# A change to a kernel

A Trainium2 kernel in Tile. Each change is traced through the code before it is run; then its result is given, and at the end why.

## The inputs

From the reference program:

~~~python
D_MODEL = 1024
BATCH = 1
SEQ = 256
DEPTH = 1
MEM_LEN = 256
HEAD_DIM = 64
LRU_WIDTH = D_MODEL // 2
LRU_BLOCKS = 8
LRU_BLOCK_W = LRU_WIDTH // LRU_BLOCKS
CONV_W = 4
LRU_C = 8.0
MOBA_HEADS = 4
MOBA_WIDTH = MOBA_HEADS * HEAD_DIM
MOBA_BLOCK = 256
MOBA_TOPK = 3
Q_CHUNK = 128
MEM_HEADS = 4
MEM_WIDTH = MEM_HEADS * HEAD_DIM
MIX_WIDTH = LRU_WIDTH + MOBA_WIDTH + MEM_WIDTH
IN_WIDTH = 2 * LRU_WIDTH + 3 * MOBA_WIDTH + MEM_WIDTH
D_FF = ((8 * D_MODEL // 3 + 127) // 128) * 128
NORM_EPS = 1e-6
kernel_name = "hymba_rglru_moba_memxattn_macaron"
_drawn_inputs = setup_inputs
def setup_inputs(seed: int = 0) -> dict:
    key = jax.random.key(seed)
    ks = jax.random.split(key, 24)
    def normal(k, shape, scale):
        return jax.random.normal(k, shape, jnp.float32) * scale
    def gain(k, n):
        return 1.0 + 0.02 * jax.random.normal(k, (DEPTH, n), jnp.float32)
    u = jax.random.uniform(ks[12], (DEPTH, LRU_WIDTH), jnp.float32, minval=0.9, maxval=0.999)
    a0 = u ** (1.0 / LRU_C)
    lam = jnp.log(a0) - jnp.log1p(-a0)
    return {
        "x": normal(ks[0], (BATCH, SEQ, D_MODEL), 1.0),
        "mem": normal(ks[1], (BATCH, MEM_LEN, D_MODEL), 1.0),
        "ffn1_norm": gain(ks[2], D_MODEL),
        "ffn1_w_in": normal(ks[3], (DEPTH, D_MODEL, 2 * D_FF), D_MODEL ** -0.5),
        "ffn1_w_out": normal(ks[4], (DEPTH, D_FF, D_MODEL), D_FF ** -0.5),
        "mix_norm": gain(ks[5], D_MODEL),
        "mem_norm": gain(ks[6], D_MODEL),
        "w_in": normal(ks[7], (DEPTH, D_MODEL, IN_WIDTH), D_MODEL ** -0.5),
        "lru_conv_w": normal(ks[8], (DEPTH, CONV_W, LRU_WIDTH), CONV_W ** -0.5),
        "lru_conv_b": normal(ks[9], (DEPTH, LRU_WIDTH), 0.01),
        "lru_a_w": normal(ks[10], (DEPTH, LRU_BLOCKS, LRU_BLOCK_W, LRU_BLOCK_W), LRU_BLOCK_W ** -0.5),
        "lru_a_b": normal(ks[11], (DEPTH, LRU_BLOCKS, LRU_BLOCK_W), 0.01),
        "lru_x_w": normal(ks[13], (DEPTH, LRU_BLOCKS, LRU_BLOCK_W, LRU_BLOCK_W), LRU_BLOCK_W ** -0.5),
        "lru_x_b": normal(ks[14], (DEPTH, LRU_BLOCKS, LRU_BLOCK_W), 0.01),
        "lru_lambda": lam,
        "moba_q_norm": gain(ks[15], HEAD_DIM),
        "moba_k_norm": gain(ks[16], HEAD_DIM),
        "mem_w_kv": normal(ks[17], (DEPTH, D_MODEL, 2 * MEM_WIDTH), D_MODEL ** -0.5),
        "mem_q_norm": gain(ks[18], HEAD_DIM),
        "mem_k_norm": gain(ks[19], HEAD_DIM),
        "w_out": normal(ks[20], (DEPTH, MIX_WIDTH, D_MODEL), MIX_WIDTH ** -0.5),
        "ffn2_norm": gain(ks[21], D_MODEL),
        "ffn2_w_in": normal(ks[22], (DEPTH, D_MODEL, 2 * D_FF), D_MODEL ** -0.5),
        "ffn2_w_out": normal(ks[23], (DEPTH, D_FF, D_MODEL), D_FF ** -0.5),
    }
def setup_inputs(seed=0):
    import zlib
    import numpy as np
    out = dict(_drawn_inputs(seed))
    spreads = {}
    factors = {'ffn1_norm': 6.277,
     'mix_norm': 6.405,
     'mem_norm': 8.0,
     'lru_conv_b': 9.424,
     'lru_a_b': 64.0,
     'lru_x_b': 55.219,
     'moba_q_norm': 8.0,
     'moba_k_norm': 8.0,
     'mem_q_norm': 8.0,
     'mem_k_norm': 8.0,
     'ffn2_norm': 21.656}
    for name, (base, spread) in spreads.items():
        noise = np.random.default_rng([zlib.crc32(name.encode()), seed]).standard_normal(out[name].shape)
        drawn = base * np.exp(spread * noise) if base else spread * noise
        out[name] = __import__('jax').numpy.asarray(drawn.astype(out[name].dtype))
    for name, factor in factors.items():
        out[name] = (out[name] * factor).astype(out[name].dtype)
    return out
~~~

## The kernel

This version passes the check below. Parts that the changes do not touch are left out, as marked.

~~~python
from contextlib import ExitStack, contextmanager
import concourse.bass as bass
import concourse.tile as tile
from concourse import mybir
from concourse._compat import with_exitstack
from concourse.masks import make_identity
F32 = mybir.dt.float32
F32R = mybir.dt.float32r
I32 = mybir.dt.int32
AF = mybir.ActivationFunctionType
OP = mybir.AluOpType
AX = mybir.AxisListType
P = 128
D = 1024
SEQ = 256
NT = SEQ // P
KT = D // P
DFF = 2816
FC = 256
NFC = DFF // FC
HD = 64
NH = 4
LRU = 512
CT = LRU // P
EPS = 1e-6
NEG = -1e30
RAW_BUFS = 3
HOOKS = (0, 6, 9)
# ... lines 29 to 41 stand in the diff
@with_exitstack
def hymba_layer(ctx, tc, x, mem, ffn1_norm, ffn1_w_in, ffn1_w_out, mix_norm, mem_norm, w_in,
                lru_conv_w, lru_conv_b, lru_a_w, lru_a_b, lru_x_w, lru_x_b, lru_lambda,
                moba_q_norm, moba_k_norm, mem_w_kv, mem_q_norm, mem_k_norm, w_out,
                ffn2_norm, ffn2_w_in, ffn2_w_out, out):
    nc = tc.nc
    pool = lambda name, bufs=1, **kw: ctx.enter_context(tc.tile_pool(name=name, bufs=bufs, **kw))
    cst = pool("cst")
# ... lines 50 to 53 left out
    hlp = pool("hl", HL_BUFS)
# ... lines 55 to 57 left out
    big = pool("big", 6)
    ps_h = pool("ps_h", 2, space=bass.MemoryType.PSUM)
    ps_t = pool("ps_t", 2, space=bass.MemoryType.PSUM)
    ps_o = pool("ps_o", 4, space=bass.MemoryType.PSUM)
    mm = nc.tensor.matmul
# ... lines 63 to 65 left out
    @contextmanager
    def in_order():
        traced = nc.cur_bb.bb.instructions
        at = len(traced)
        yield
        last = {}
        for i in traced[at:]:
            if i.engine in last:
# ... lines 74 to 90 stand in the diff
            self.tiles, self.loads, self.raw = tiles, loads, None
        def load(self, part=None):
            if self.raw is None:
                self.raw = rawp.tile([P, 2048], F32, name="raw")
                self.todo = self.loads(self.raw)
            n = len(self.todo) if part is None else part
            for dst, src in self.todo[:n]:
                nc.sync.dma_start(dst, src)
            self.todo = self.todo[n:]
        def halve(self, i, ways=1, pool_ways=()):
            raw = self.raw[:, i * 1024:(i + 1) * 1024]
            hi = hlp.tile([P, 1024], F32R, name="whi")
            lo = hlp.tile([P, 1024], F32R, name="wlo")
            for w in range(ways):
                s = slice(w * 1024 // ways, (w + 1) * 1024 // ways)
                nc.scalar.activation(hi[:, s], raw[:, s], AF.Copy)
                sub = nc.gpsimd.tensor_sub if w in pool_ways else nc.vector.tensor_sub
                sub(lo[:, s], raw[:, s], hi[:, s].bitcast(F32))
                k = self.tiles // 2
                yield hi.rearrange("p (k n) -> p k n", k=k), lo.rearrange("p (k n) -> p k n", k=k)
    def finish(steps):
        for u in steps:
            pass
        return u
    def in_unit(w, c0s, width, k0, single=False):
        wv = w[0].rearrange("(k p) n -> p k n", p=P)
        def loads(raw):
# ... lines 118 to 121 left out
            return [(v[:, :, s], wv[:, k0:k0 + 4, c0:c0 + width]) for s, c0 in enumerate(c0s)]
# ... lines 123 to 126 left out
    def split(dh, dl, src):
        nc.scalar.activation(dh, src, AF.Copy)
        nc.vector.tensor_sub(dl, src, dh.bitcast(F32))
    def rsqrt(ss, n, count, out):
        v = sm.tile([P, n], F32, name="var", tag="var")
        nc.gpsimd.tensor_scalar(v, ss, 1.0 / count, EPS, op0=OP.mult, op1=OP.add)
        nc.gpsimd.tensor_tensor(out, v, mhalf[:, :n], op=OP.pow)
    def row_scale(a, name):
        scr = cm.tile([P, D], mybir.dt.bfloat16, name="scr", tag="scr", bufs=1)
        ss = sm.tile([P, 1], F32, name="ss", tag="ss")
        nc.scalar.activation(scr, a, AF.Square, accum_out=ss)
        keep = sm.tile([P, 1], F32, name=name, tag="keep", bufs=16)
        rsqrt(ss, 1, D, keep)
        return keep
    def transposed(a, g, t, pre, src_pool=None):
        return finish(transposed_steps(a, g, t, pre, src_pool))
    def transposed_steps(a, g, t, pre, src_pool=None):
        pl = src_pool or xtp
        h = pl.tile([P, KT, P], F32R, name=f"{pre}h{t}", tag=f"xh{t}" if src_pool is None else "big")
        l = pl.tile([P, KT, P], F32R, name=f"{pre}l{t}", tag=f"xl{t}" if src_pool is None else "big")
        ps, ss = [], []
        for b in range(2):
            p = ps_t.tile([P, 4, P], F32, name="tp", tag="tp")
            ps.append(p)
            for k in range(4):
                nc.tensor.transpose(p[:, k, :], a[:, (4 * b + k) * P:(4 * b + k + 1) * P], ident)
            yield h, l
        for b in range(2):
            s = cm.tile([P, 4, P], F32, name="xg", tag="xg")
            ss.append(s)
            nc.vector.tensor_mul(s, ps[b], g[:, 4 * b:4 * b + 4, None].to_broadcast([P, 4, P]))
            yield h, l
        for b in range(2):
            nc.scalar.activation(h[:, 4 * b:4 * b + 4, :], ss[b], AF.Copy)
            yield h, l
        for b in range(2):
            ks = slice(4 * b, 4 * b + 4)
            nc.vector.tensor_sub(l[:, ks, :], ss[b], h[:, ks, :].bitcast(F32))
            yield h, l
    stream = []
    def project(units, xT, use, wide=False):
        hs = {}
        high, low = ((0, 0),), ((0, 1), (1, 0))
        def part(q):
            def go(u, ts=range(NT), parts=high + low):
                for t in ts:
                    if t not in hs:
                        hs[t] = (ps_o if wide else ps_h).tile([P, 512], F32, name="h", tag="o" if wide else "h")
                    x = xT()[t]
                    for k in range(2):
# ... lines 177 to 185 stand in the diff
    def ffn(xT, rs, w1, w2, first, done, hooks={}):
        st = {}
        def begin():
            st["cx"] = ExitStack()
            st["ff"] = st["cx"].enter_context(tc.tile_pool(name="ff", bufs=2))
            st["rh"], st["rr"] = [], []
            for t in range(NT):
                a = sm.tile([P, 1], F32, name="rh", tag="keep", bufs=16)
                nc.vector.tensor_scalar(a, rs[t], 0.5, None, op0=OP.mult)
                b = sm.tile([P, 1], F32, name="rr", tag="keep", bufs=16)
                nc.vector.tensor_mul(b, a, rs[t])
                st["rh"].append(a)
                st["rr"].append(b)
            st["o"] = [[None, None], [None, None]]
        def use(c):
            def go(t, h):
                if c == 0 and t == 0:
                    begin()
                ff = st["ff"]
                th = ff.tile([P, FC], F32, name="th", tag="th")
                nc.scalar.activation(th, h[:, :FC], AF.Tanh, scale=st["rh"][t])
                s1 = ff.tile([P, FC], F32, name="s1", tag="s1")
                nc.vector.scalar_tensor_tensor(s1, th, 1.0, h[:, :FC], op0=OP.add, op1=OP.mult)
                g = ff.tile([P, FC], F32, name="g", tag="g", bufs=3)
                nc.vector.scalar_tensor_tensor(g, h[:, FC:], st["rr"][t], s1, op0=OP.mult, op1=OP.mult)
                st["g", c, t] = g
                if c == 0 and t == 1:
                    turn(0)
            return go
        def turn(c):
            ff = st["ff"]
            p = ps_t.tile([P, 2, NT, P], F32, name="tp", tag="tp")
            for t in range(NT):
                for k in range(2):
                    nc.tensor.transpose(p[:, k, t, :], st["g", c, t][:, k * P:(k + 1) * P], ident)
            gh = ff.tile([P, 2, NT, P], F32R, name="gh", tag="gh")
            gl = ff.tile([P, 2, NT, P], F32R, name="gl", tag="gl")
            split(gh, gl, p)
            st["gT", c] = gh, gl
        def rows(c, k, t, hfs, u):
            gh, gl = st["gT", c]
            for hf in hfs:
                if c == k == 0:
                    st["o"][t][hf] = ps_o.tile([P, 512], F32, name="o", tag="o")
            for g, parts in ((gh, (0, 1)), (gl, (0,))):
                for hf in hfs:
                    for j in parts:
                        mm(st["o"][t][hf], lhsT=g[:, k, t, :], rhs=u[j][:, 0, hf * 512:(hf + 1) * 512],
                           start=c == k == 0 and g is gh and j == 0, stop=c == NFC - 1 and k == 1 and g is gl)
        def second(c, k):
            def go(u):
                if c < NFC - 1:
                    for t in range(NT):
                        rows(c, k, t, (0, 1), u)
                    if k == (c < NFC - 2):
                        turn(c + 1)
                    if k == 1:
                        hooks.get(c, lambda: None)()
                elif k == 0:
                    st["u"] = u
                else:
                    for t in range(NT):
                        for hf in range(2):
                            rows(c, 0, t, (hf,), st["u"])
                            rows(c, 1, t, (hf,), u)
                        done(t, st["o"][t])
                    st["cx"].close()
            return go
        for c in range(NFC):
            units = [in_unit(w1, (c * FC, DFF + c * FC), FC, k0, first and c == 0) for k0 in (0, 4)]
            project(units, xT, use(c), c == 1)
# ... lines 257 to 261 left out
    ident = cst.tile([P, P], F32, name="ident")
# ... lines 263 to 273 left out
        p = ps_t.tile([P, n], F32, name="tp", tag="tp")
# ... lines 275 to 278 left out
    cols = {}
# ... lines 280 to 285 left out
    def parameters():
# ... lines 287 to 296 left out
        rows = cst.tile([n, P], F32, name="prm")
        at = 0
        for name, src, k in srcs:
# ... lines 300 to 309 left out
        for name, w in (("wa", lru_a_w), ("wx", lru_x_w)):
            wt = cst.tile([P, CT, P], F32, name=name)
            nc.gpsimd.memset(wt, 0.0)
            for i in range(2):
                nc.sync.dma_start(wt[i * HD:(i + 1) * HD, :, i * HD:(i + 1) * HD],
                                    w[0].rearrange("(c s) i o -> s i c o", s=2)[i])
            cols[name] = wt
        for name in ("ba", "bx"):
            h = cst.tile([P, CT], F32, name=name + "h")
            nc.vector.tensor_scalar(h, cols[name], 0.5, None, op0=OP.mult)
            cols[name + "h"] = h
        h = cst.tile([P, CT], F32, name="ban")
        nc.vector.tensor_scalar(h, cols["ba"], -1.0, None, op0=OP.mult)
        cols["ban"] = h
        for name, q, k in (("gb", "nq", "nk"), ("gc", "nmq", "nmk")):
            h = cst.tile([P, 1], F32, name=name)
            nc.vector.scalar_tensor_tensor(h, cols[q], 0.125, cols[k], op0=OP.mult, op1=OP.mult)
            cols[name] = h
        lam = cols["lam"]
        t0 = cst.tile([P, CT], F32, name="sp0")
        nc.scalar.activation(t0, lam, AF.Abs)
        e0 = cst.tile([P, CT], F32, name="sp1")
        nc.scalar.activation(e0, t0, AF.Exp, scale=-1.0)
        d0 = cst.tile([P, CT], F32, name="sp2")
        nc.vector.tensor_scalar(d0, e0, 2.0, None, op0=OP.add)
        nc.vector.reciprocal(d0, d0)
        y0 = cst.tile([P, CT], F32, name="sp3")
        nc.vector.tensor_mul(y0, e0, d0)
        y2 = cst.tile([P, CT], F32, name="sp4")
        nc.vector.tensor_mul(y2, y0, y0)
        acc = cst.tile([P, CT], F32, name="sp5")
        nc.vector.tensor_scalar(acc, y2, 1.0 / 17, None, op0=OP.mult)
        for m in (15, 13, 11, 9, 7, 5, 3):
            nc.vector.scalar_tensor_tensor(acc, acc, 1.0 / m, y2, op0=OP.add, op1=OP.mult)
        nc.vector.scalar_tensor_tensor(acc, acc, 1.0, y0, op0=OP.add, op1=OP.mult)
        nl = cst.tile([P, CT], F32, name="sp6")
        nc.vector.tensor_scalar(nl, lam, -1.0, 0.0, op0=OP.mult, op1=OP.max)
        sp2 = cst.tile([P, CT], F32, name="sp7")
        nc.vector.scalar_tensor_tensor(sp2, acc, 2.0, nl, op0=OP.mult, op1=OP.add)
        spm4 = cst.tile([P, CT], F32, name="sp8")
        nc.vector.tensor_scalar(spm4, sp2, -4.0, None, op0=OP.mult)
        nc.vector.tensor_scalar(sp2, sp2, 2.0, None, op0=OP.mult)
        cols["sp2"], cols["spm4"] = sp2, spm4
        dist = cm.tile([P, P], F32, name="dist", tag="xg")
        nc.gpsimd.iota(dist, pattern=[[-1, P]], base=0, channel_multiplier=1, allow_small_or_imprecise_dtypes=True)
        b_diag = cst.tile([P, NH, P], F32, name="b_diag")
        b_low = cst.tile([P, NH, P], F32, name="b_low")
        for i, h in enumerate(ORDER):
            slope = 2.0 ** (-8.0 * (h + 1) / NH)
            nc.gpsimd.tensor_scalar(b_low[:, i, :], dist, -slope, -slope * P, op0=OP.mult, op1=OP.add)
            nc.gpsimd.tensor_scalar(b_diag[:, i, :], dist, -slope, None, op0=OP.mult)
            nc.gpsimd.affine_select(out=b_diag[:, i, :], in_=b_diag[:, i, :], compare_op=OP.is_ge, fill=NEG,
                                    base=0, pattern=[[-1, P]], channel_multiplier=1)
        cols["b_diag"], cols["b_low"] = b_diag, b_low
    x1, xT1, r2 = [None, None], [None, None], [None, None]
    def after1(t, o):
        x1[t] = resp.tile([P, D], F32, name=f"xb{t}", tag="res")
        for hf in range(2):
            cs = slice(hf * 512, (hf + 1) * 512)
            nc.vector.scalar_tensor_tensor(x1[t][:, cs], o[hf], 0.5, xs[t][:, cs], op0=OP.mult, op1=OP.add)
        xT1[t] = transposed(x1[t], cols["g2"], t, "b")
        r2[t] = row_scale(x1[t], f"r2_{t}")
    mT, rm = [None, None], [None, None]
    def memory(t):
        a = resp.tile([P, D], F32, name=f"mem{t}", tag="res")
        nc.sync.dma_start(a, mem2d[t * P:(t + 1) * P, :])
        mT[t] = transposed(a, cols["gm"], t, "m", big)
        rm[t] = row_scale(a, f"rm_{t}")
    ffn(lambda: xT, r1, ffn1_w_in, ffn1_w_out, True, after1,
        {HOOKS[0]: lambda: later(parameters), HOOKS[1]: lambda: later(memory, 0), HOOKS[2]: lambda: later(memory, 1)})
    mix = ExitStack()
    L = {}
    def heads_T(name, src, n, dsts):
        wk = L["wk"]
# ... lines 384 to 403 stand in the diff
        return e
    def evac_heads(h, r, name, t):
        e = L["wk"].tile([P, 2 * NH, HD + 1], F32, name=f"{name}{t}", tag=name, bufs=2)
        nc.gpsimd.memset(e[:, :, HD:], 1.0)
        nc.scalar.activation(e[:, :, :HD], h.rearrange("p (h d) -> p h d", d=HD), AF.Copy, scale=r)
        return e
    def use_kv(t, h):
        if t == 0:
            L["wk"] = mix.enter_context(tc.tile_pool(name="mx", bufs=2))
            L["mkT"] = L["wk"].tile([P, 2, SEQ], F32, name="mkT", tag="mkT", bufs=1)
            L["mv"] = []
        e = evac_heads(h, rm[t], "mkv", t)
        at(f"mk{t}", heads_T, f"mk{t}", e[:, :NH, :HD], NH, [(L["mkT"][:, :, t * P:(t + 1) * P], None)])
        L["mv"].append(e[:, NH:, :])
    marks["kv"] = len(stream)
    project([in_unit(mem_w_kv, (0,), 512, k0) for k0 in (0, 4)], lambda: mT, use_kv, wide=False)
    def mix_in(c0, use):
        project([in_unit(w_in, (c0,), 512, k0) for k0 in (0, 4)], lambda: xT1, use)
    def use_x(t, h):
        if t == 0:
            xc = L["xc"] = xcp.tile([P, CT, 3 + SEQ], F32, name="xc")
            nc.gpsimd.memset(xc[:, :, 0:3], 0.0)
# ... lines 426 to 475 stand in the diff
        for c in range(CT):
# ... lines 477 to 561 stand in the diff
                rs = sm.tile([P, NH, 1], F32, name="rsum", tag="rsum", bufs=8)
                nc.vector.reciprocal(rs, ys[t][:, :, HD:])
                y = wk.tile([P, 2, 2, HD], F32, name="yn", tag=f"hsq{NH}")
                nc.vector.tensor_mul(y.rearrange("p j i d -> p i j d"),
# ... lines 566 to 649 stand in the diff
        def go(u):
            held.append((name, k, u))
            if len(held) < 4:
                return
            now[0] = marks["kv"] + 24
            run_tasks()
            for t in range(NT):
# ... lines 657 to 663 stand in the diff
                r3[t] = row_scale(x2[t], f"r3_{t}")
            mix.close()
        return go
    for r0, fns in ((512, [out_part("yb", k, k == 0) for k in range(2)]),
                    (0, [out_part("ya", k, False) for k in range(2)]),
                    (256, [out_held("ya", k) for k in (2, 3)]),
                    (768, [out_held("yc", k) for k in range(2)])):
        unit = out_unit(w_out, r0)
        stream.extend((unit, k, fn) for k, fn in enumerate(fns))
    def after2(t, o):
        for hf in range(2):
            y = big.tile([P, 512], F32, name="fin", tag="big")
            cs = slice(hf * 512, (hf + 1) * 512)
            nc.vector.scalar_tensor_tensor(y, o[hf], 0.5, x2[t][:, cs], op0=OP.mult, op1=OP.add)
            nc.sync.dma_start(out2d[t * P:(t + 1) * P, cs], y)
    ffn(lambda: xT2, r3, ffn2_w_in, ffn2_w_out, False, after2)
    order = []
    for u, _, _ in stream:
        if u not in order:
            order.append(u)
    loaded = [0]
    def load_ahead(i):
        done = order.index(stream[i][0]) if i < len(stream) else len(order)
        while loaded[0] < min(len(order), done + RAW_BUFS):
            order[loaded[0]].load()
            loaded[0] += 1
    def start():
# ... lines 691 to 697 left out
        load_ahead(0)
        step = lambda g, n: [next(g) for _ in range(n)][-1]
        halves = [stream[i][0].halve(stream[i][1], 2, POOL[i]) for i in range(4)]
        go = [stream[i][2] for i in range(4)]
        early = cst.tile([P, 1], F32, name="early")
        nc.vector.memset(early, 0.0)
        nc.scalar.activation(early, early, AF.Tanh)
        g1 = rows_T(gr, KT, "g1")
        x0 = transposed_steps(xs[0], g1, 0, "a")
        x1_ = transposed_steps(xs[1], g1, 1, "a")
        us = [step(halves[0], 2)]
        xT[0] = step(x0, 5)
        go[0](us[0], (0,), ((0, 0),))
        step(x0, 3)
        step(x1_, 2)
        go[0](us[0], (0,), ((0, 1), (1, 0)))
        us.append(step(halves[1], 2))
        xT[1] = step(x1_, 2)
        go[1](us[1], (0,))
        step(x1_, 4)
        go[0](us[0], (1,))
        go[1](us[1], (1,))
        for i in (2, 3):
            us.append(step(halves[i], 2))
        go[2](us[2])
        for t in range(NT):
            r1[t] = row_scale(xs[t], f"r1_{t}")
        go[3](us[3])
# ... lines 726 to 745 stand in the diff
            order_kept.close()
            marks["mixer"] = False
        ready[i] = None
_INS = ["x", "mem", "ffn1_norm", "ffn1_w_in", "ffn1_w_out", "mix_norm", "mem_norm", "w_in",
        "lru_conv_w", "lru_conv_b", "lru_a_w", "lru_a_b", "lru_x_w", "lru_x_b", "lru_lambda",
        "moba_q_norm", "moba_k_norm", "mem_w_kv", "mem_q_norm", "mem_k_norm", "w_out",
        "ffn2_norm", "ffn2_w_in", "ffn2_w_out"]
_OUT = ((1, SEQ, D), "float32")
def kernel(**inputs):
# ... lines 755 to 758 left out
    arrays, args = {}, []
    for name in _INS:
        a = np.ascontiguousarray(inputs[name])
        arrays[f"in_{name}"] = a
        args.append(nc.dram_tensor(f"in_{name}", a.shape, mybir.dt.from_np(a.dtype), kind="ExternalInput").ap())
    o = nc.dram_tensor("out_0", _OUT[0], mybir.dt.from_np(np.dtype(_OUT[1])), kind="ExternalOutput").ap()
    with tile.TileContext(nc) as tc:
        hymba_layer(tc, *args, o)
    r = run_bass_kernel_spmd(nc, [arrays], core_ids=[0])
    return r.results[0]["out_0"]
~~~

## The check

Each version is built for the chip and then run in the instruction-level simulator with its race detector on. The run must end, and the outputs must be finite and agree with the reference within bounds. A version can fail by a data race, a semaphore race, a deadlock, NaN or inf, wrong values, a read of memory that it has not written, or a refusal by the build. The simulator fills memory that was never written with NaN and refuses most reads of bytes that still belong to an earlier tile. Tile gives a tile its slot at its first write; tiles of one tag take their slots in the order in which the code first writes them, while other ready work may be reordered; a deadlock over slots is found when the kernel is built.

## Change 1, to the kernel above

~~~diff
--- before.py
+++ after.py
@@ -29,13 +29,25 @@
 HL_BUFS = 7
 AHEAD = 3
 POOL = ((0, 1), (), (), ())
-PLAN = dict(mk0=4, mk0_n=5, mk0_t=6, mk1=4, mk1_n=5, mk1_t=6.5, lx0=8.5, lx1=9, conv0=9.5, conv1=9.5, conv2=10, conv3=10,
-            gate_a=12, gate_x=12.5, lru0=13.5, lru1=14.5, lru2=15.5, lru3=16.5, lru4=17, lru5=18, lru6=18.5,
-            qk0=12, qk0_n=13, qk0_t=13.5, qk1=12.5, qk1_n=13.5, qk1_t=14, sb0=14.5, sb1=15,
-            vc0=16, vc0_n=17, vc0_t=17.5, vc1=16.5, vc1_n=17.5, vc1_t=18, sc0=18.5, sc1=19,
-            yb0=16.5, yb1=17, yb2=17.5, yb3=18, yb4=18.5, yb5=19, yc0=20.5, yc1=21, yc2=21.5, yc3=22, yc4=22.5, yc5=23,
-            g0=20, g1=20.5, out0=21, out1=21.5)
-DEEP = (-4, 16, 6)
+PLAN = dict(
+    mk0=4.2, mk0_r=4.5, mk0_n=5.3, mk0_t=6, mk0_c=6.25, mk1=4.2, mk1_r=4.6, mk1_n=5.6, mk1_t=6.75, mk1_c=7, lx0=8.5,
+    lx0_c=8.75, lx1=9, lx1_c=9.25, conv0=9.5, conv1=10, gate_a=12, gate_a_r=12.2, gate_x=12.5, gate_x_r=12.8,
+    lead=17, rate=13.5, rate_d=14, decay=14.75, newton0=15.5, newton1=15.75, newton2=16, newton3=16.5, root=16.5,
+    drive=17.25, drive2=17.75, scan0=18.5, scan1=19, qk0=12, qk0_r=12.25, qk0_n=13.25, qk0_t=13.75, qk0_c=14,
+    qk1=12.4, qk1_r=12.75, qk1_n=13.75, qk1_t=14.25, qk1_c=14.5, sb0=14.75, sb0_m=15, sb0_e=15.5, sb1=15,
+    sb1_m=15.5, sb1_e=16, vc0=16, vc0_r=16.25, vc0_n=17, vc0_t=17.5, vc0_c=17.75, vc1=16.5, vc1_r=16.75, vc1_n=17.5,
+    vc1_t=18, vc1_c=18.25, sc0=18.5, sc0_m=18.7, sc0_e=18.9, sc1=19, sc1_m=19.25, sc1_e=19.75, yb_p0=16.75,
+    yb_p1=17, yb_p2=17.5, yb_p3=18, yb_c0=17, yb_c1=17.25, yb_c2=17.75, yb_c3=18.25, yb_y0=17.5, yb_y1=17.75,
+    yb_y2=18.25, yb_y3=18.75, yb_n=18.9, yb_t=19.5, yb_s=19.6, yc_p0=21, yc_p1=21.75, yc_p2=22, yc_p3=22.25,
+    yc_c0=21.2, yc_c1=21.9, yc_c2=22.2, yc_c3=22.5, yc_y0=21.8, yc_y1=22.2, yc_y2=22.5, yc_y3=22.8, yc_n=22.9,
+    yc_t=23.4, yc_s=23.6, g0=19.9, g0_t=20, g0_m=20.3, out0=20.5, out0_m=20.7, g1=20.4, g1_t=20.6, g1_m=20.9,
+    out1=21.25, out1_m=21.4)
+NEEDS = dict(
+    conv0=("lx0_c",), conv1=("lx0_c",), gate_a=("conv0", "conv1"), gate_x=("conv0", "conv1"), rate=("gate_a_r",),
+    drive=("root", "lead"), out0_m=("scan0", "scan1"), out1_m=("scan0", "scan1"), sb0=("qk0_c",), sb1=("qk0_c", "qk1_c"),
+    sc0=("vc0_c", "mk0_c", "mk1_c"), sc1=("vc1_c", "mk0_c", "mk1_c"),
+    **{f"{y}_p{x}": (f"{s}0_e", f"{s}1_e") for y, s in (("yb", "sb"), ("yc", "sc")) for x in range(4)})
+SPLIT = [n - 6 for n in range(28)]
 ORDER = (0, 2, 1, 3)
 GELU_C = 0.7978845608028654
 GELU_K = 0.044715
@@ -74,17 +86,19 @@
                 tc.add_manual_dep(i, last[i.engine], mybir.DependencyInfo(
                     mybir.DependencyClass.NoSync, mybir.DependencyReason.DATA), reason="in_order")
             last[i.engine] = i.name
-    now, marks, tasks = [0], {}, []
+    now, marks, tasks, traced = [0], {}, [], set()
     def at(name, fn, *args):
-        tasks.append((marks["kv"] + PLAN[name], fn, args))
+        tasks.append((marks["kv"] + PLAN[name], fn, args, name))
     def run_tasks():
-        while due := [t for t in tasks if t[0] <= now[0]]:
+        ready_ = lambda t: t[0] <= now[0] and all(n in traced for n in NEEDS.get(t[3], ()))
+        while due := [t for t in tasks if ready_(t)]:
             task = min(due, key=lambda t: t[0])
             tasks.remove(task)
             task[1](*task[2])
-    def between(t):
-        if t == 0 and marks.get("mixer"):
-            now[0] += 0.5
+            traced.add(task[3])
+    def between(steps):
+        if marks.get("mixer"):
+            now[0] += steps
             run_tasks()
     class Unit:
         def __init__(self, tiles, loads):
@@ -177,9 +191,9 @@
                         for i, j in parts:
                             mm(hs[t], lhsT=x[i][:, 2 * q + k, :], rhs=u[j][:, k, :],
                                start=q == k == i == j == 0, stop=q == 3 and k == 1 and i == 1)
-                    if q == 3:
-                        use(t, hs[t])
-                    between(t)
+                        if q == 3 and k == 1:
+                            use(t, hs[t])
+                        between(0.25)
             return go
         for q in range(4):
             stream.append((units[q // 2], q % 2, part(q)))
@@ -384,20 +398,26 @@
         sq = wk.tile([P, n, HD], F32, name="hsq", tag=f"hsq{n}")
         nc.scalar.activation(sq, src, AF.Square)
         ss = sm.tile([P, n], F32, name="hss", tag="hss")
-        nc.vector.tensor_reduce(ss, sq, axis=AX.X, op=OP.add)
         r = sm.tile([P, n], F32, name="hr", tag="hr")
-        rsqrt(ss, n, HD, r)
-        at(name + "_n", lambda: nc.vector.tensor_mul(sq, src, r[:, :, None].to_broadcast([P, n, HD])))
-        at(name + "_t", turn_heads, sq.rearrange("p h d -> p (h d)"), n, dsts)
-    def turn_heads(qf, n, dsts):
-        p = ps_t.tile([P, n // 2, P], F32, name="tp", tag="tp")
-        for j in range(n // 2):
-            nc.tensor.transpose(p[:, j, :], qf[:, j * P:(j + 1) * P], ident)
-        for i, (dst, gain) in enumerate(dsts):
-            if gain is None:
-                nc.scalar.activation(dst, p[:, 2 * i:2 * i + 2, :], AF.Copy)
-            else:
-                nc.scalar.activation(dst, p[:, 2 * i:2 * i + 2, :], AF.Copy, scale=gain[:, 0:1])
+        def reduce():
+            nc.vector.tensor_reduce(ss, sq, axis=AX.X, op=OP.add)
+            rsqrt(ss, n, HD, r)
+            at(name + "_n", norm)
+        def norm():
+            nc.vector.tensor_mul(sq, src, r[:, :, None].to_broadcast([P, n, HD]))
+            at(name + "_t", turn)
+        def turn():
+            p = ps_t.tile([P, n // 2, P], F32, name="tp", tag="tp")
+            for j in range(n // 2):
+                nc.tensor.transpose(p[:, j, :], sq[:, 2 * j:2 * j + 2, :].rearrange("p h d -> p (h d)"), ident)
+            at(name + "_c", copy, p)
+        def copy(p):
+            for i, (dst, gain) in enumerate(dsts):
+                if gain is None:
+                    nc.scalar.activation(dst, p[:, 2 * i:2 * i + 2, :], AF.Copy)
+                else:
+                    nc.scalar.activation(dst, p[:, 2 * i:2 * i + 2, :], AF.Copy, scale=gain[:, 0:1])
+        at(name + "_r", reduce)
     def evac(h, r, name, tag="ev", bufs=3):
         e = L["wk"].tile([P, 512], F32, name=name, tag=tag, bufs=bufs)
         nc.scalar.activation(e, h, AF.Copy, scale=r)
@@ -426,50 +446,60 @@
         e = evac(h, r2[t], f"lx{t}")
         at(f"lx{t}", turn_x, t, e)
     def turn_x(t, e):
-        xc = L["xc"]
         p = ps_t.tile([P, CT, P], F32, name="tp", tag="tp")
         for c in range(CT):
             nc.tensor.transpose(p[:, c, :], e[:, c * P:(c + 1) * P], ident)
-        nc.scalar.activation(xc[:, :, 3 + t * P:3 + (t + 1) * P], p, AF.Copy)
+        at(f"lx{t}_c", copy_x, t, p)
+    def copy_x(t, p):
+        nc.scalar.activation(L["xc"][:, :, 3 + t * P:3 + (t + 1) * P], p, AF.Copy)
         if t == 1:
-            for c in range(CT):
-                at(f"conv{c}", conv, c)
+            at("conv0", conv, (0, 1))
+            at("conv1", conv, (2, 3))
             at("gate_a", gates, "a")
             at("gate_x", gates, "x")
-    def conv(c):
+    def conv(cs):
         xc, cw, cb = L["xc"], cols["cw"], cols["cb"]
-        if c == 0:
+        if cs[0] == 0:
             L["xb"] = big.tile([P, CT, SEQ], F32, name="xb", tag="big")
-        xb = L["xb"][:, c, :]
-        nc.vector.tensor_scalar(xb, xc[:, c, 3:3 + SEQ], cw[:, 3 * CT + c:3 * CT + c + 1], cb[:, c:c + 1],
-                                op0=OP.mult, op1=OP.add)
+        xb = L["xb"]
+        for c in cs:
+            nc.vector.tensor_scalar(xb[:, c, :], xc[:, c, 3:3 + SEQ], cw[:, 3 * CT + c:3 * CT + c + 1], cb[:, c:c + 1],
+                                    op0=OP.mult, op1=OP.add)
         for j in (2, 1, 0):
-            nc.vector.scalar_tensor_tensor(xb, xc[:, c, j:j + SEQ], cw[:, j * CT + c:j * CT + c + 1], xb,
-                                           op0=OP.mult, op1=OP.add)
+            for c in cs:
+                nc.vector.scalar_tensor_tensor(xb[:, c, :], xc[:, c, j:j + SEQ], cw[:, j * CT + c:j * CT + c + 1],
+                                               xb[:, c, :], op0=OP.mult, op1=OP.add)
     def gates(name):
         xb = L["xb"]
         if name == "a":
             L["er"] = big.tile([P, CT, SEQ], F32, name="er", tag="big")
         g = L["t" + name] = big.tile([P, CT, SEQ], F32, name="t" + name, tag="big")
         w, bh = cols["w" + name], cols["b" + name + "h"]
+        ps = []
         for half in range(2):
             p = ps_o.tile([P, 2, SEQ], F32, name="gp", tag="o")
             for j in range(2):
                 c = 2 * half + j
                 mm(p[:, j, :], lhsT=w[:, c, :], rhs=xb[:, c, :], start=True, stop=True)
-            for j in range(2):
-                c = 2 * half + j
-                nc.scalar.activation(g[:, c, :], p[:, j, :], AF.Tanh, scale=0.5, bias=bh[:, c:c + 1])
+            ps.append(p)
+        def read():
+            for c in range(CT):
+                p = ps[c // 2][:, c % 2, :]
+                nc.scalar.activation(g[:, c, :], p, AF.Tanh, scale=0.5, bias=bh[:, c:c + 1])
                 if name == "a":
-                    nc.scalar.activation(L["er"][:, c, :], p[:, j, :], AF.Relu, scale=-1.0, bias=cols["ban"][:, c:c + 1])
-        if name == "x":
-            for n, fn in enumerate((rate, decay, decay2, root, drive, drive2, scan)):
-                at(f"lru{n}", fn)
+                    nc.scalar.activation(L["er"][:, c, :], p, AF.Relu, scale=-1.0, bias=cols["ban"][:, c:c + 1])
+            if name == "x":
+                at("rate", rate)
+                at("lead", lead)
+        at(f"gate_{name}_r", read)
     def rate():
         er, ta = L["er"], L["ta"]
         nc.scalar.activation(er, er, AF.Exp, scale=-1.0)
         nc.scalar.activation(ta, ta, AF.Abs)
-        nc.vector.scalar_tensor_tensor(ta, ta, 1.0, er, op0=OP.add, op1=OP.mult)
+        at("rate_d", rate2)
+    def rate2():
+        nc.vector.scalar_tensor_tensor(L["ta"], L["ta"], 1.0, L["er"], op0=OP.add, op1=OP.mult)
+        at("decay", decay)
     def decay():
         ta = L["ta"]
         th = L["th"] = big.tile([P, CT, SEQ], F32, name="lth", tag="big")
@@ -477,85 +507,97 @@
             nc.scalar.activation(th[:, c, :], ta[:, c, :], AF.Tanh, scale=cols["sp2"][:, c:c + 1])
         for c in range(CT):
             nc.scalar.activation(ta[:, c, :], ta[:, c, :], AF.Exp, scale=cols["spm4"][:, c:c + 1])
-    def decay2():
+        at("newton0", newton, 0)
+    def newton(n):
         ea, th = L["ta"], L["th"]
-        m = L["m"] = big.tile([P, CT, SEQ], F32, name="lm", tag="big")
-        nc.vector.tensor_scalar(ea, ea, 1.0, None, op0=OP.add)
-        nc.vector.scalar_tensor_tensor(m, th, 1.0, ea, op0=OP.add, op1=OP.mult)
-        nc.vector.scalar_tensor_tensor(m, m, 4.0, ea, op0=OP.subtract, op1=OP.mult)
+        if n == 0:
+            L["m"] = big.tile([P, CT, SEQ], F32, name="lm", tag="big")
+            nc.vector.tensor_scalar(ea, ea, 1.0, None, op0=OP.add)
+        m = L["m"]
+        if n == 1:
+            nc.vector.scalar_tensor_tensor(m, th, 1.0, ea, op0=OP.add, op1=OP.mult)
+            at("root", root)
+        if n == 2:
+            nc.vector.scalar_tensor_tensor(m, m, 4.0, ea, op0=OP.subtract, op1=OP.mult)
+        if n == 3:
+            nc.vector.tensor_scalar(ea, m, -0.5, -1.0, op0=OP.mult, op1=OP.add)
+            at("drive", drive)
+            return
+        at(f"newton{n + 1}", newton, n + 1)
     def root():
         nc.scalar.activation(L["th"], L["th"], AF.Sqrt)
+    def lead():
+        nc.vector.scalar_tensor_tensor(L["tx"], L["tx"], 1.0, L["xb"], op0=OP.add, op1=OP.mult)
     def drive():
-        ea, m, tx = L["ta"], L["m"], L["tx"]
-        nc.vector.tensor_scalar(ea, m, -0.5, -1.0, op0=OP.mult, op1=OP.add)
-        nc.vector.scalar_tensor_tensor(tx, tx, 1.0, L["xb"], op0=OP.add, op1=OP.mult)
-    def drive2():
-        th, m, tx = L["th"], L["m"], L["tx"]
+        th, m = L["th"], L["m"]
         nc.vector.scalar_tensor_tensor(m, m, -0.25, th, op0=OP.mult, op1=OP.mult)
         nc.vector.memset(m[:, :, 0:1], 0.5)
-        nc.vector.tensor_mul(m, m, tx)
-    def scan():
+        at("drive2", drive2)
+    def drive2():
+        nc.vector.tensor_mul(L["m"], L["m"], L["tx"])
+        at("scan0", scan, (0, 1))
+        at("scan1", scan, (2, 3))
+    def scan(cs):
         hl = L["hl"] = L["xc"][:, :, 3:]
-        for c in range(CT):
+        for c in cs:
             nc.vector.tensor_tensor_scan(hl[:, c, :], L["ta"][:, c, :], L["m"][:, c, :], 0.0, op0=OP.mult, op1=OP.add)
     mix_in(0, use_x)
-    def softmax_rows(s, w, from_psum):
+    def exps(pr, s, nm):
+        for h in range(NH):
+            nc.scalar.activation(pr[:, h, :], s[h // 2][:, h % 2, :] if s else pr[:, h, :], AF.Exp, bias=nm[:, h:h + 1])
+    def scores(name, t, q, k, w, masked):
+        pr = L["wk"].tile([P, NH, w], F32, name="pr", tag="pr", bufs=3)
         nm = sm.tile([P, NH], F32, name="nm", tag="nm")
-        if from_psum:
-            pr = L["wk"].tile([P, NH, w], F32, name="pr", tag="pr", bufs=3)
-            for j in range(2):
-                nc.vector.tensor_reduce(nm[:, 2 * j:2 * j + 2], s[j], axis=AX.X, op=OP.max, negate=True)
-        else:
-            pr = s
-            nc.vector.tensor_reduce(nm, s, axis=AX.X, op=OP.max, negate=True)
-        for h in range(NH):
-            i = s[h // 2][:, h % 2, :] if from_psum else s[:, h, :]
-            nc.scalar.activation(pr[:, h, :], i, AF.Exp, bias=nm[:, h:h + 1])
-        return pr
-    def moba_scores(t):
-        w = (t + 1) * P
-        pr = L["wk"].tile([P, NH, w], F32, name="pr", tag="pr", bufs=3)
+        ss = []
         for i in range(2):
             s = ps_o.tile([P, 2, w], F32, name="s", tag="o")
             rows = slice(i * HD, (i + 1) * HD)
             for j in range(2):
-                mm(s[:, j, :], lhsT=L["qT"][rows, j, t * P:(t + 1) * P], rhs=L["kT"][rows, j, :w], start=True, stop=True)
-            hs = slice(2 * i, 2 * i + 2)
-            if t:
-                nc.vector.tensor_add(pr[:, hs, :P], s[:, :, :P], cols["b_low"][:, hs, :])
-            nc.vector.tensor_add(pr[:, hs, t * P:], s[:, :, t * P:], cols["b_diag"][:, hs, :])
-        L["pb"].append(softmax_rows(pr, w, False))
-    def mem_scores(t):
-        ss = []
-        for i in range(2):
-            s = ps_o.tile([P, 2, SEQ], F32, name="s", tag="o")
-            rows = slice(i * HD, (i + 1) * HD)
-            for j in range(2):
-                mm(s[:, j, :], lhsT=L["cT"][rows, j, t * P:(t + 1) * P], rhs=L["mkT"][rows, j, :], start=True, stop=True)
+                mm(s[:, j, :], lhsT=L[q][rows, j, t * P:(t + 1) * P], rhs=L[k][rows, j, :w], start=True, stop=True)
             ss.append(s)
-        L["pc"].append(softmax_rows(ss, SEQ, True))
+        def highest():
+            for i, s in enumerate(ss):
+                hs = slice(2 * i, 2 * i + 2)
+                if masked and t:
+                    nc.vector.tensor_add(pr[:, hs, :P], s[:, :, :P], cols["b_low"][:, hs, :])
+                if masked:
+                    nc.vector.tensor_add(pr[:, hs, t * P:], s[:, :, t * P:], cols["b_diag"][:, hs, :])
+                else:
+                    nc.vector.tensor_reduce(nm[:, hs], s, axis=AX.X, op=OP.max, negate=True)
+            if masked:
+                nc.vector.tensor_reduce(nm, pr, axis=AX.X, op=OP.max, negate=True)
+            at(f"{name}{t}_e", raised)
+        def raised():
+            exps(pr, None if masked else ss, nm)
+        L[name][t] = pr
+        at(f"{name}{t}_m", highest)
     def attend(name, pr, v, causal, y_pool, y_tag):
         wk = L["wk"]
-        pT, ys = [], []
+        pT, ys, done = {}, [], []
         def turn(x):
             p = ps_t.tile([P, NT, NT, P], F32, name="tp", tag="tp")
             for t in range(NT):
                 for k in range(t + 1 if causal else NT):
                     nc.tensor.transpose(p[:, t, k, :], L[pr][t][:, x, k * P:(k + 1) * P], ident)
-            o = wk.tile([P, NT, NT, P], F32, name="pT", tag="pT")
+            at(f"{name}_c{x}", copy, x, p)
+        def copy(x, p):
+            o = pT[x] = wk.tile([P, NT, NT, P], F32, name="pT", tag="pT")
             if causal:
                 nc.scalar.activation(o[:, 0, 0, :], p[:, 0, 0, :], AF.Copy)
                 nc.scalar.activation(o[:, 1], p[:, 1], AF.Copy)
             else:
                 nc.scalar.activation(o, p, AF.Copy)
-            pT.append(o)
+            at(f"{name}_y{x}", product, x)
         def product(x):
-            if x == 0:
+            if not ys:
                 ys.extend(y_pool.tile([P, NH, HD + 1], F32, name="y", tag=y_tag) for _ in range(NT))
             for t in range(NT):
                 n = t + 1 if causal else NT
                 for k in range(n):
                     mm(ys[t][:, x, :], lhsT=pT[x][:, t, k, :], rhs=L[v][k][:, ORDER[x], :], start=k == 0, stop=k == n - 1)
+            done.append(x)
+            if len(done) == NH:
+                at(f"{name}_n", end)
         def end():
             yn = []
             for t in range(NT):
@@ -566,84 +608,84 @@
                                      ys[t][:, :, :HD].rearrange("p (i j) d -> p i j d", i=2),
                                      rs.rearrange("p (i j) o -> p i j o", i=2).to_broadcast([P, 2, 2, HD]))
                 yn.append(y)
-            at(name + "5", turn_y, yn)
+            at(f"{name}_t", turn_y, yn)
         def turn_y(yn):
             p = ps_t.tile([P, 2, SEQ], F32, name="tp", tag="tp")
             for t in range(NT):
                 for j in range(2):
                     nc.tensor.transpose(p[:, j, t * P:(t + 1) * P], yn[t][:, j].rearrange("p i d -> p (i d)"), ident)
+            at(f"{name}_s", parts, p)
+        def parts(p):
             yy = big.tile([P, 2, 2, SEQ], F32R, name=name, tag="big")
             split(yy[:, 0], yy[:, 1], p)
             L[name] = yy[:, 0], yy[:, 1]
-        pieces = (((turn, 0), (turn, 1)), ((product, 0), (turn, 2)), ((product, 1), (turn, 3)), ((product, 2),), ((product, 3),))
-        for n, piece in enumerate(pieces):
-            def do(n=n, piece=piece):
-                for fn, x in piece:
-                    fn(x)
-                if n == 4:
-                    end()
-            at(f"{name}{n}", do)
+        for x in range(NH):
+            at(f"{name}_p{x}", turn, x)
     def use_qk(t, h):
         if t == 0:
             L["qT"] = L["wk"].tile([P, 2, SEQ], F32, name="qT", tag="qT", bufs=1)
             L["kT"] = L["wk"].tile([P, 2, SEQ], F32, name="kT", tag="kT", bufs=1)
-            L["pb"] = []
+            L["sb"] = {}
         e = evac(h, r2[t], f"qk{t}").rearrange("p (h d) -> p h d", d=HD)
         ts_ = slice(t * P, (t + 1) * P)
         at(f"qk{t}", heads_T, f"qk{t}", e, 2 * NH, [(L["qT"][:, :, ts_], cols["gb"]), (L["kT"][:, :, ts_], None)])
-        at(f"sb{t}", moba_scores, t)
+        at(f"sb{t}", scores, "sb", t, "qT", "kT", (t + 1) * P, True)
     mix_in(2 * LRU, use_qk)
     def use_vc(t, h):
         if t == 0:
             L["cT"] = L["wk"].tile([P, 2, SEQ], F32, name="cT", tag="cT", bufs=1)
-            L["v"], L["pc"] = [], []
+            L["v"], L["sc"] = [], {}
         e = evac_heads(h, r2[t], "vc", t)
         L["v"].append(e[:, :NH, :])
         at(f"vc{t}", heads_T, f"vc{t}", e[:, NH:, :HD], NH, [(L["cT"][:, :, t * P:(t + 1) * P], cols["gc"])])
-        at(f"sc{t}", mem_scores, t)
+        at(f"sc{t}", scores, "sc", t, "cT", "mkT", SEQ, False)
         if t == 1:
-            attend("yb", "pb", "v", True, ps_o, "o")
-            attend("yc", "pc", "mv", False, ps_h, "h")
+            attend("yb", "sb", "v", True, ps_o, "o")
+            attend("yc", "sc", "mv", False, ps_h, "h")
     mix_in(2 * LRU + 512, use_vc)
     def use_g(t, h):
         wk = L["wk"]
-        if t == 0:
-            L["gy"] = [None, None]
         e = evac(h, r2[t], f"lg{t}", tag="lg", bufs=2)
         sq = wk.tile([P, LRU], F32, name="gsq", tag="ev", bufs=3)
         nc.scalar.activation(sq, h, AF.Square, scale=r2[t])
-        at(f"g{t}", gelu, t, e, sq)
-        at(f"out{t}", lru_out, t)
-    def gelu(t, e, sq):
-        nc.vector.scalar_tensor_tensor(sq, sq, 1.0 / GELU_K, e, op0=OP.add, op1=OP.mult)
-        nc.scalar.activation(sq, sq, AF.Tanh, scale=GELU_C * GELU_K)
-        nc.vector.scalar_tensor_tensor(e, sq, 1.0, e, op0=OP.add, op1=OP.mult)
-        L["gy"][t] = e
-    def lru_out(t):
-        if t == 0:
-            L["ya"] = [big.tile([P, CT, SEQ], F32R, name=f"ya{i}", tag="big") for i in range(2)]
-        ts_ = slice(t * P, (t + 1) * P)
-        p = ps_t.tile([P, CT, P], F32, name="tp", tag="tp")
-        for c in range(CT):
-            nc.tensor.transpose(p[:, c, :], L["gy"][t][:, c * P:(c + 1) * P], ident)
-        ya = L["wk"].tile([P, CT, P], F32, name="ya", tag="ev", bufs=3)
-        nc.vector.scalar_tensor_tensor(ya, p, 0.5, L["hl"][:, :, ts_], op0=OP.mult, op1=OP.mult)
-        split(L["ya"][0][:, :, ts_], L["ya"][1][:, :, ts_], ya)
+        def cube():
+            nc.vector.scalar_tensor_tensor(sq, sq, 1.0 / GELU_K, e, op0=OP.add, op1=OP.mult)
+            at(f"g{t}_t", tanh)
+        def tanh():
+            nc.scalar.activation(sq, sq, AF.Tanh, scale=GELU_C * GELU_K)
+            at(f"g{t}_m", product)
+        def product():
+            nc.vector.scalar_tensor_tensor(e, sq, 1.0, e, op0=OP.add, op1=OP.mult)
+            at(f"out{t}", turn)
+        def turn():
+            p = ps_t.tile([P, CT, P], F32, name="tp", tag="tp")
+            for c in range(CT):
+                nc.tensor.transpose(p[:, c, :], e[:, c * P:(c + 1) * P], ident)
+            at(f"out{t}_m", gate, p)
+        def gate(p):
+            if "ya" not in L:
+                L["ya"] = [big.tile([P, CT, SEQ], F32R, name=f"ya{i}", tag="big") for i in range(2)]
+            ts_ = slice(t * P, (t + 1) * P)
+            ya = wk.tile([P, CT, P], F32, name="ya", tag="ev", bufs=3)
+            nc.vector.scalar_tensor_tensor(ya, p, 0.5, L["hl"][:, :, ts_], op0=OP.mult, op1=OP.mult)
+            split(L["ya"][0][:, :, ts_], L["ya"][1][:, :, ts_], ya)
+        at(f"g{t}", cube)
     mix_in(LRU, use_g)
     x2, xT2, r3 = [None, None], [None, None], [None, None]
     def out_rows(y, k, t, hfs, u, first, last):
+        assert {"ya": f"out{t}_m", "yb": "yb_s", "yc": "yc_s"}[y] in traced
         for i, parts in ((0, (0, 1)), (1, (0,))):
             for hf in hfs:
                 for j in parts:
-                    mm(L["o"][t][hf], lhsT=y[i][:, k, t * P:(t + 1) * P], rhs=u[j][:, 0, hf * 512:(hf + 1) * 512],
+                    mm(L["o"][t][hf], lhsT=L[y][i][:, k, t * P:(t + 1) * P], rhs=u[j][:, 0, hf * 512:(hf + 1) * 512],
                        start=first and i == j == 0, stop=last and i == 1)
     def out_part(name, k, first):
         def go(u):
             if first:
                 L["o"] = [[ps_o.tile([P, 512], F32, name="o", tag="o") for _ in range(2)] for _ in range(NT)]
             for t in range(NT):
-                out_rows(L[name], k, t, (0, 1), u, first, False)
-                between(t)
+                out_rows(name, k, t, (0, 1), u, first, False)
+                between(0.5)
         return go
     held = []
     def out_held(name, k):
@@ -657,7 +699,7 @@
                 x2[t] = resp.tile([P, D], F32, name=f"xd{t}", tag="res")
                 for hf in range(2):
                     for n, (y, i, w) in enumerate(held):
-                        out_rows(L[y], i, t, (hf,), w, False, n == 3)
+                        out_rows(y, i, t, (hf,), w, False, n == 3)
                     cs = slice(hf * 512, (hf + 1) * 512)
                     nc.vector.tensor_add(x2[t][:, cs], L["o"][t][hf], x1[t][:, cs])
                 xT2[t] = transposed(x2[t], cols["g3"], t, "c")
@@ -726,20 +768,24 @@
         return us
     with in_order():
         ready = start()
+    def split_next():
+        u, half, _ = stream[len(ready)]
+        ready.append(finish(u.halve(half)))
+        load_ahead(len(ready))
     order_kept = ExitStack()
     for i, (_, _, consume) in enumerate(stream):
         step = i - marks["kv"]
         if step == 0:
             marks["mixer"] = True
             order_kept.enter_context(in_order())
-        ahead = DEEP[2] if DEEP[0] <= step < DEEP[1] else AHEAD
-        while len(ready) < min(len(stream), i + 1 + ahead):
-            u, half, _ = stream[len(ready)]
-            ready.append(finish(u.halve(half)))
-            load_ahead(len(ready))
+            tasks.extend((i + p, split_next, (), "split") for p in sorted(SPLIT)[len(ready) - i:])
         now[0] = i
         if step >= 0:
             run_tasks()
+        while len(ready) < (min(len(stream), i + 1 + AHEAD) if step < 0 or step > 27 else 0):
+            split_next()
+        while step < 0 and SPLIT[0] <= step and len(ready) < marks["kv"] + sum(p <= step for p in SPLIT):
+            split_next()
         if i > 3:
             consume(ready[i])
         if step == 27:
~~~

### Trace

1. Hunks in diff order.
- Constants: `PLAN` gets finer entries, `NEEDS` and `SPLIT` are new, `DEEP` goes.
- `run_tasks` records names in `traced` and gates on `NEEDS`; `between(steps)` advances time by its argument.
- `project` calls `use` and `between(0.25)` inside the k loop.
- `heads_T` becomes reduce, norm, turn, copy (tags `hsq*`, `hss`, `hr`, `tp`).
- `turn_x`, `conv`, `gates`, `rate`, `decay`, `newton`, `root`, `lead`, `drive`, `scan` are divided (tags `tp`, `o`, `big`).
- `scores` replaces `moba_scores` and `mem_scores` (tags `pr`, `nm`, `o`).
- `attend` is divided (`tp`, `pT`, `o`, `h`, `rsum`, `hsq4`, `big`), and so is `use_g` (`lg`, `ev`, `tp`, `big`).
- `out_rows` takes a name and asserts on it. The main loop splits weights through tasks.

2. Weight splitting. `SPLIT` is -6..21, so half n of the mixer is split at time n-6. At step -6 the second `while` raises `ready` to kv+1, and at step -1 to kv+6. At step 0 the slice `sorted(SPLIT)[6:]` leaves p = 0..21, which are halves 6..27. Every half therefore exists before its `consume`. Are `HL_BUFS = 7` slots enough? At time p, from 0 on, halves p..p+6 are live, which is seven. The last `between` of step p-1 already reaches now = p, but all matmuls of that step are traced before it. Slot p-1 thus has all its readers traced. The last trip, p = 21, splits half 27. At step 28 `step > 27` resumes the `AHEAD` rule, and half 28 is split before it is consumed.

3. Raw loads: `load_ahead(len(ready))` still runs after each split, loading at most three units from the one about to be split. The raw tile being replaced has both halves traced. No wait points forward.

4. Names. `in_order` assigns its own local `traced` and `at`, so the outer set and function are untouched. `parameters` likewise has a local `at`. Task tuples now have four fields, and both `at` and the `tasks.extend` line supply four. The body of `later` is left out and is not changed.

5. The main hazard: inside `in_order` each engine follows trace order, and a `tp` tile now stays open between its transposes and a copy traced later. With two `ps_t` slots, would a third `tp` be written while two are open? The ticks are quarters up to 20, halves from 20 to 24. By hand:
- 6 mk0_t, 6.25 mk0_c; 6.75 mk1_t, 7 mk1_c; 8.5/8.75 lx0; 9/9.25 lx1: one open.
- 13.75/14 qk0; 14.25/14.5 qk1: one open.
- 16.75 yb_p0; at 17 yb_p1 precedes or follows yb_c0: at most two. 17.25 yb_c1.
- 17.5 yb_p2 and vc0_t: two. 17.75 closes both with yb_c2 and vc0_c.
- 18 yb_p3 and vc1_t: two. 18.25 closes both.
- 19.5 yb_t, 19.75 yb_s. 20.5 out0. At 21, out0_m (20.7) goes before yc_p0 (21).
- 21.5: yc_c0 (21.2), out1 (21.25), out1_m (21.4).
- 22: yc_p1, yc_y0, yc_c1, yc_p2, in time order.
- 22.5: yc_c2 (22.2) before yc_p3 (22.25), then yc_c3. 23.5 yc_t, 24 yc_s.
The count never reaches three, because `min(due, key=lambda t: t[0])` drains by time even on coarse ticks.

6. The four `ps_o` slots. gate_a takes two at 12 and reads them at 12.25; gate_x takes two at 12.5 and reads them at 13. sb0 takes two at 14.75, sb1 two at 15. Their reader for masked scores is `highest`, at 15 and 15.5. yb_y0 takes two at 17.5, sc0 two at 18.5: four. At 19 sc0_e and yb_n both have 18.9, below sc1's 19, so they are traced first and free all four. sc1 takes two and sc1_e frees them at 19.75. The four output accumulators of step 20 then find every reader traced.

7. `ps_h`: yc's `ys` are first written at 22, after the g projection was evacuated by use at steps 19.5 and 20. They close at 23 with yc_n. ffn2 takes `h` only from step 28.

8. SBUF rotations. `pT` has two slots: yb_c2 at 17.75 needs yb_y0 (17.5), and yb_c3 at 18.25 needs yb_y1 (17.75). For yc, y0 (21.8) comes before c1, and y1 (22.2) before c3 (22.5). `pr` has three: sc1's is the fourth, first written at 19.75, after yb_p3 (18) last read sb0's. `ev` has three: gsq0, gsq1, ya; the second ya at 21.5 takes gsq0's slot, last read by g0_m at 20.5. `hsq4`: the yn tiles at 19 follow vc_t at 17.5 and 18, and yc's at 23 follow yb_t. `nm` and `hr` have at most two live. The bufs of `sm` stand in left-out lines, but the passing code already held two `hr` across mk0_n and mk1_n under `in_order`.

9. `big`, six slots. The four memory tiles end at step 3. Then xb, ta, er, tx, lth, lm make six. er ends at rate_d (14), xb at lead (17), lth and tx at 17.75. yb comes at 19.75, ya0 and ya1 at 21, yc at 24. Each finds a tile whose last reader is traced.

10. Values of the LRU chain. Does `root` overwrite `th` before it is read raw? newton1 reads it and only then queues root with 16.5. newton3 writes ea from m at 16.5, before drive rescales m at 17.25. `drive=("root", "lead")` covers `th` and `tx`, which `drive` and `drive2` read, and lead runs at 17 after gate_x_r at 13. The memset to 0.5 still lies between the scaling and the product with tx. drive2 queues the scans, so they follow. Scans write over `xc` from column 3, whose conv readers ended at 10. `conv` interleaves columns but keeps j = 2, 1, 0 for each.

11. Scores and outputs. sb0 reads kT[:128] after qk0_c; sb1 needs both copies. sc needs vc and both mk copies. Masked scores fill pr and then take one reduce; the others exponentiate from `ss`, with operands on the former partitions. The asserts hold: yb_s at 19.75 before step 20, out0_m at 21 and out1_m at 21.5 before step 22, yc_s at 24 before 27. Resetting now to 24 at step 27 leaves nothing pending.

12. PSUM groups: each x of `product` still finishes its k loop before the next start in that bank, so the bit clearing of a starting matmul, which the Trainium skill's PSUM page puts at bank × quadrant, hits no open group. DVE and ACT reads of one score bank are separated by Tile's dependencies. Engines and memories of the operands are those of the former instructions; GpSimd touches only SBUF in `rsqrt`.

13. Weighing. No cycle, early read or altered formula was found. The riskiest new access is the open `tp` tile between turn and copy, tightest at 17.5 to 18.25; it is closed by the copies at 17.75 and 18.25 and by the time-ordered `min(due, ...)`. The remaining doubt lies in left-out pool sizes. The forecast is a pass.

Verdict before the run: it passes the check (chance of passing: 90 in 100).

### Result

The version passed the check.

## Why change 1 passed

A near version deadlocked:

~~~text
DeadlockException: Deadlock detected!
Tile whi_417 (needed by I-419, InstActivation from kernel.py::113) is waiting for a slot of tag 'whi' (without tag= or offset=, a tile's tag is its name) of pool 'hl' (bufs=7); all of that tag's slots are held by whi_381, whi_385, whi_391, whi_395, whi_402, whi_406, whi_413.
Tile h_1010 (needed by I-1011, InstMatmult from kernel.py::185) is waiting for a slot of tag 'h' (without tag= or offset=, a tile's tag is its name) of pool 'ps_h' (bufs=2); all of that tag's slots are held by h_1003, h_915.
[cut]
~~~

From that version to this one (the hunks that bear on the fault; 11 others are left out):

~~~diff
--- before.py
+++ after.py
@@ -781,5 +785,5 @@
         while len(ready) < (min(len(stream), i + 1 + AHEAD) if step < 0 or step > 27 else 0):
             split_next()
-        while step < 0 and len(ready) < marks["kv"] + sum(p <= step for p in SPLIT):
+        while step < 0 and SPLIT[0] <= step and len(ready) < marks["kv"] + sum(p <= step for p in SPLIT):
             split_next()
         if i > 3:
~~~

The easiest place to break was the filling of `ready` before the mixer. `sum(p <= step for p in SPLIT)` is 0 below step -6, so the bound on `len(ready)` is `marks["kv"]`, the whole of the first FFN. The passing version keeps that loop shut with `SPLIT[0] <= step`. Until then `i + 1 + AHEAD` rules, and from step -6 at most seven halves are live, as many as `HL_BUFS`, but for step -1: there the last half but one of the first FFN, whose matmuls are traced with the last one's, makes eight.

The near version has only `step < 0`. On the first loop trip, four halves ready, it traces every split up to the mixer before half 4 is consumed. Its message fits. The seven held tiles and the waiting one run from `whi_381` to `whi_417`, 36 ids for eight halves, too few for `project` matmuls between them. `h_1010` is numbered far later and waits on `ps_h`.

The exact path from full `whi` slots to the held `h` tiles is only likely: the message is cut and part of the stream order is left out. The rule, from the code and the message, is that a split may be traced further ahead of its reader than `bufs=7` allows only if the readers of the halves that hold the slots wait for nothing behind that split. The new `PLAN` times, `NEEDS` and the dictionaries for `sb` and `sc` were not run apart, so the message does not show what they prevent. Tile found this while building, so nothing reached a chip.

The trace in hindsight. Step 2 decided it: its counts for steps -6 and 21 recount to seven live halves, the one for step -1 to eight. It took for granted that the second `while` starts at -6 and did not name the guard `SPLIT[0] <= step`; step 13 ranked the `tp` tile first instead.

Step 7 is false in "by use at steps 19.5 and 20": `use` runs before `between(0.25)`, so the times are 19.25 and 19.75. Step 9 is false in "lth and tx at 17.75": `drive` last reads lth at 17.25; only tx is read at 17.75. Neither changes a conclusion.

Step 8 rested the bufs of `sm` on left-out lines, and step 13 left pool sizes open; the build and run settle both for this version.

To carry over. When a fill loop's bound comes from a count over a schedule, evaluate the bound on the first trip, before the schedule begins, and compare the tiles traced ahead of their readers with the pool's `bufs`.
